# A change to a kernel

A Trainium2 kernel in Tile. Each change is traced through the code before it is run; then its result is given, and at the end why.

## The inputs

From the reference program:

~~~python
D_MODEL = 1024
BATCH = 1
SEQ = 1024
DEPTH = 2
GRID_W = 64
CTX_LEN = 256
N_EVEN = (DEPTH + 1) // 2
N_ODD = DEPTH // 2
EPS = 1e-6
CHUNK = 64
Q_BLOCK = 128
ROPE_THETA = 10000.0
MLSTM_HEADS = 4
MLSTM_DH = 128
MLSTM_W = MLSTM_HEADS * MLSTM_DH
HYENA_W = 512
HYENA_ORDER = 2
HYENA_SHORT = 3
HYENA_EMB = 33
HYENA_BANDS = (HYENA_EMB - 1) // 2
HYENA_FFN = 64
HYENA_NFILT = HYENA_ORDER * 2 * HYENA_W
HYENA_FAST_DECAY = 0.3
HYENA_SLOW_DECAY = 1.5
HYENA_TARGET = 1e-2
GDN_HEADS = 4
GDN_DK = 128
GDN_DV = 128
GDN_CONV = 3
MLA_HEADS = 4
MLA_NOPE = 128
MLA_ROPE = 64
MLA_QK = MLA_NOPE + MLA_ROPE
MLA_V = 128
MLA_Q_RANK = 384
MLA_KV_RANK = 256
D_FF = ((8 * D_MODEL // 3 + 127) // 128) * 128
FFN_CONV = 3
EVEN_LAYOUT = (('mq', MLSTM_W), ('mk', MLSTM_W), ('mv', MLSTM_W), ('mo', MLSTM_W),
               ('mi', 2 * MLSTM_HEADS), ('mf', 2 * MLSTM_HEADS), ('hy', (HYENA_ORDER + 1) * HYENA_W))
EVEN_CTX_STATE = ('mk', 'mv', 'mi', 'mf')
F32 = jnp.float32
~~~

The reference program's inputs, by name, type and shape:

~~~text
x: float32 [1, 1024, 1024]
c: float32 [1, 1024]
ctx: float32 [1, 256, 1024]
c_ctx: float32 [1024]
mod_w: float32 [2, 1024, 6144]
mod_b: float32 [2, 6144]
a_w_in: float32 [1, 1024, 3600]
a_i_bias: float32 [1, 8]
a_f_bias: float32 [1, 8]
a_norm_g: float32 [1, 512]
b_conv_w: float32 [1, 3, 1536]
b_conv_b: float32 [1, 1536]
b_f_w1: float32 [1, 33, 64]
b_f_b1: float32 [1, 64]
b_f_w2: float32 [1, 64, 64]
b_f_b2: float32 [1, 64]
b_f_w3: float32 [1, 64, 64]
b_f_b3: float32 [1, 64]
b_f_w4: float32 [1, 64, 2048]
b_f_freq: float32 [1, 64]
b_d: float32 [1, 2, 512]
ab_w_out: float32 [1, 1024, 1024]
cd_w_in: float32 [1, 1024, 2768]
c_conv_w: float32 [1, 3, 1536]
c_conv_b: float32 [1, 1536]
c_a_log: float32 [1, 2, 4]
c_dt_bias: float32 [1, 2, 4]
c_norm_g: float32 [1, 128]
d_q_norm_g: float32 [1, 384]
d_w_q_up: float32 [1, 384, 768]
d_kv_norm_g: float32 [1, 256]
d_w_kv_up: float32 [1, 256, 1024]
d_qn_g: float32 [1, 192]
d_kn_g: float32 [1, 192]
cd_w_out: float32 [1, 1024, 1024]
ffn_w_up: float32 [2, 1024, 5632]
ffn_conv_w: float32 [2, 3, 5632]
ffn_conv_b: float32 [2, 5632]
ffn_w_down: float32 [2, 2816, 1024]
~~~

## The kernel

This version passes the check below. Parts that the changes do not touch are left out, as marked.

~~~python
from contextlib import ExitStack
import concourse.bass as bass
import concourse.tile as tile
from concourse import mybir
from concourse._compat import with_exitstack
F32 = mybir.dt.float32
F32R = mybir.dt.float32r
I32 = mybir.dt.int32
BF16 = mybir.dt.bfloat16
ACTF = mybir.ActivationFunctionType
ALU = mybir.AluOpType
AX = mybir.AxisListType
PSUM = bass.MemoryType.PSUM
D = 1024
KT = 8
LAT = 1024
CTX = 256
TP = LAT + CTX + 2
C0 = LAT + 1
DFF = 2816
NF = DFF // 128
EPS = 1e-6
LAT_CH = [(0, 512), (512, 512)]
ALL_CH = LAT_CH + [(LAT, CTX + 2)]
class State:
    pass
# ... lines 27 to 42 stand in the diff
    with tc.tile_pool(name=f"mw{layer}", bufs=3, reuse_waits="tile") as wp, \
            tc.tile_pool(name=f"mo{layer}", bufs=1, reuse_waits="tile") as op, \
            tc.tile_pool(name=f"mp{layer}", bufs=1, space=PSUM, reuse_waits="tile") as pp, \
            tc.tile_pool(name=f"mq{layer}", bufs=2, space=PSUM, reuse_waits="tile") as pq:
        for gr in range(3):
            ps = pp.tile([128, 512], F32, tag="mp", name="mp")
            for k in range(KT):
                w = wp.tile([128, 2048], F32, tag="mw", name="mw")
                nc.sync.dma_start(out=w, in_=g.ap["mod_w"][layer, gr, k])
                for c in range(4):
                    nc.tensor.matmul(ps[32 * c:32 * c + 32, :], g.sc[:, k, :], w[:, 512 * c:512 * c + 512],
                                     start=(k == 0), stop=(k == KT - 1), tile_position=(0, 32 * c))
            sb = op.tile([128, 512], F32, tag="mo", name="mo")
            nc.scalar.activation(out=sb, in_=ps, func=ACTF.Copy)
            for b in range(4):
# ... lines 58 to 67 left out
def emit_norm(g, layer, x, which, hhi, hlo, with_ctx):
# ... lines 69 to 71 left out
    with tc.tile_pool(name="nq", bufs=2, reuse_waits="tile") as qp, \
            tc.tile_pool(name="ns", bufs=2, reuse_waits="tile") as sp, \
            tc.tile_pool(name="nps", bufs=2, space=PSUM, reuse_waits="tile") as pp, \
# ... lines 75 to 80 left out
        for c0, n, s in chunks:
            nb = n // 128
            ss = pp.tile([128, 4], F32, tag="nss", name="nss")
            sqs = []
            for k in range(KT):
                sq = qp.tile([128, 512], F32, tag=f"nq{k}", name="nq", bufs=1)
                nc.scalar.activation(out=sq[:, :n], in_=x[:, k, c0:c0 + n], func=ACTF.Square)
                sqs.append(sq)
            for b in range(nb):
                for k in range(KT):
                    nc.tensor.matmul(ss[:, b:b + 1], sqs[k][:, 128 * b:128 * b + 128], g.ones[:, 0:1],
# ... lines 92 to 107 left out
def load_w(g, pool, rawp, src, tag):
# ... lines 109 to 111 left out
    hi = pool.tile([128, 1024], F32R, tag=tag + "h", name=tag + "h")
    lo = pool.tile([128, 1024], F32R, tag=tag + "l", name=tag + "l")
# ... lines 114 to 135 left out
def emit_ffn(g, layer, x, h, with_ctx):
# ... lines 137 to 141 left out
    with tc.tile_pool(name=f"fr{layer}", bufs=2, reuse_waits="tile") as rawp, \
            tc.tile_pool(name=f"fw{layer}", bufs=2, reuse_waits="tile") as wp, \
            tc.tile_pool(name=f"fc{layer}", bufs=1, reuse_waits="tile") as cp, \
# ... lines 145 to 148 left out
        for f in range(NF):
# ... lines 150 to 157 left out
            gate, up = cv
# ... lines 159 to 180 left out
def emit_filters(g):
    nc, tc = g.nc, g.tc
    ap = g.ap
    with ExitStack() as es:
        cp = es.enter_context(tc.tile_pool(name="flc", bufs=1, reuse_waits="tile"))
        rp = es.enter_context(tc.tile_pool(name="flr", bufs=2, reuse_waits="tile"))
# ... lines 187 to 203 left out
        with tc.tile_pool(name="flp", bufs=2, space=PSUM, reuse_waits="tile") as pp:
            for i in range(3):
                ps = pp.tile([64, 1536], F32, tag="flp", name="flp")
                src = featT if i == 0 else hdn
# ... lines 208 to 218 left out
        pp = es.enter_context(tc.tile_pool(name="flq", bufs=8, space=PSUM, reuse_waits="tile"))
# ... lines 220 to 227 left out
        for o in range(2):
            for s in range(2):
# ... lines 230 to 232 left out
                order = list(range(1, nt)) + [0]
                l1r = None
                for ti, t in enumerate(order):
                    if s == 0:
                        q0 = 512 * (t % 2) + t // 2
                        hs = hdn[:, q0:q0 + 509:4]
                    else:
                        hs = hdn[:, LAT + 128 * t:LAT + 128 * t + 128]
# ... lines 241 to 308 left out
def emit_hyena(g):
    nc, tc = g.nc, g.tc
    ap = g.ap
    with ExitStack() as es:
# ... lines 313 to 323 left out
        def bank():
            return pp.tile([128, 512], F32, tag="hyp", name="hyp")
        for hf in range(2):
# ... lines 327 to 333 left out
            for o in range(2):
                wh = cp.tile([128, 2, 4, 2, 256], F32R, tag="wh", name="wh")
                wl = cp.tile([128, 2, 4, 2, 256], F32R, tag="wl", name="wl")
                for jt in range(2):
# ... lines 338 to 360 left out
                    U = rp.tile([128, 4, 2, 256], F32, tag="U", name="U")
# ... lines 362 to 376 left out
                    W = t2.rearrange("p a b c -> p (a b) c")
# ... lines 378 to 398 left out
                else:
                    for cb in range(2):
                        cs = slice(128 * cb, 128 * cb + 128)
# ... lines 402 to 432 left out
        def bank():
            return pp.tile([128, 512], F32, tag="hcp", name="hcp")
        tt = nc.vector.tensor_tensor
# ... lines 436 to 485 left out
def transposes(g, ps, srcs):
    for i, (src, dst) in enumerate(srcs):
        g.nc.tensor.transpose(dst, src, g.ident[:src.shape[0], :src.shape[0]])
# ... lines 489 to 497 left out
def emit_even_in(g, h, m):
# ... lines 499 to 501 left out
    with ExitStack() as es:
        pp = es.enter_context(tc.tile_pool(name="eip", bufs=2, space=PSUM, reuse_waits="tile"))
        pt = es.enter_context(tc.tile_pool(name="eit", bufs=2, space=PSUM, reuse_waits="tile"))
        with tc.tile_pool(name="evw", bufs=1, reuse_waits="tile") as vp:
# ... lines 506 to 528 left out
        for j in range(25):
# ... lines 530 to 534 left out
            elif j < 9:
                dst = (m.kT if j < 5 else m.qT)[:, (j - 1) % 4]
                for a, b, n in ((0, 0, LAT), (LAT, C0, CTX)):
                    nc.scalar.activation(out=dst[:, a:a + n], in_=ps[:, b:b + n], func=ACTF.Copy,
                                         scale=(128 ** -0.5 if j < 5 else 1.0))
# ... lines 540 to 544 left out
            elif j < 21:
# ... lines 546 to 549 left out
                src = [co[:, 512 * (t % 2) + t // 2:512 * (t % 2) + t // 2 + 509:4] for t in range(8)] + \
# ... lines 551 to 566 left out
def emit_mlstm(g, m):
    nc, tc = g.nc, g.tc
    ap = g.ap
    tt = nc.vector.tensor_tensor
    ts = nc.vector.tensor_scalar
    act = nc.scalar.activation
    NC = 10
    with ExitStack() as es:
# ... lines 575 to 579 left out
        ts(maskf, tri, 1.0, 1e30, op0=ALU.subtract, op1=ALU.mult)
# ... lines 581 to 587 left out
        tt(out=selt, in0=selc[:, 0], in1=selc[:, 1], op=ALU.add)
# ... lines 589 to 610 left out
        with tc.tile_pool(name="mlq", bufs=2, space=PSUM, reuse_waits="tile") as pq, \
# ... lines 612 to 631 left out
            for i in range(NC):
                for d in range(2):
# ... lines 634 to 636 left out
                    last = 128 * c + (127 if d == 0 else 0)
# ... lines 638 to 668 left out
        wk = es.enter_context(tc.tile_pool(name="mlw", bufs=2, reuse_waits="tile"))
        hs = B([128, NC, 4, 128], "hs")
# ... lines 671 to 674 left out
        seen = set()
        for i in range(NC):
            for d in range(2):
                c = orders[d][i]
                cs = slice(128 * c, 128 * c + 128)
# ... lines 680 to 685 left out
                Dm = wk.tile([128, 4, 128], F32, tag="Dm", name="Dm")
                for hh in range(4):
                    act(out=Dm[:, hh], in_=R[:, hh], func=ACTF.Exp, bias=cv[:, c, d, hh:hh + 1])
                S = pS.tile([128, 4, 128], F32, tag="S", name="S")
# ... lines 690 to 742 left out
                ss = wk.tile([128, 4], F32, tag="ss", name="ss")
                junk = wk.tile([128, 128], F32, tag="junk", name="junk")
                for hh in range(4):
                    act(out=junk, in_=hs[:, c, hh], func=ACTF.Square, accum_out=ss[:, hh:hh + 1])
                rs = wk.tile([128, 4], F32, tag="rs", name="rs")
# ... lines 748 to 753 left out
                mo = wk.tile([128, 4, 128], F32, tag="mmo", name="mmo")
# ... lines 755 to 758 left out
def emit_out(g, layer, x, wname, with_ctx):
# ... lines 760 to 763 left out
    with tc.tile_pool(name="oum", bufs=1, reuse_waits="tile") as mp, tc.tile_pool(name="our", bufs=2, reuse_waits="tile") as rawp, \
            tc.tile_pool(name="ouw", bufs=2, reuse_waits="tile") as wp, tc.tile_pool(name="oup", bufs=4, space=PSUM, reuse_waits="tile") as pp:
# ... lines 766 to 779 left out
def emit_even(g):
# ... lines 781 to 783 left out
    with ExitStack() as es:
        hs = ExitStack()
        hp = hs.enter_context(tc.tile_pool(name="evh", bufs=1, side="right", reuse_waits="tile"))
        hh = hp.tile([128, KT, TP], F32R, name="hh0")
        hl = hp.tile([128, KT, TP], F32R, name="hl0")
        with tc.tile_pool(name="evx", bufs=1, reuse_waits="tile") as xp:
# ... lines 790 to 807 left out
def log1p_small(nc, pool, out, e, shape, tag):
    tt = nc.vector.tensor_tensor
    ts = nc.vector.tensor_scalar
# ... lines 811 to 813 left out
    ts(z, e, 2.0, None, op0=ALU.add)
    nc.vector.reciprocal(out=z, in_=z)
    tt(out=z, in0=e, in1=z, op=ALU.mult)
    tt(out=w, in0=z, in1=z, op=ALU.mult)
# ... lines 818 to 821 left out
    ts(out, q, 2.0, None, op0=ALU.mult)
def emit_odd_in(g, h, m):
    nc, tc = g.nc, g.tc
    ap = g.ap
    with ExitStack() as es:
        pp = es.enter_context(tc.tile_pool(name="oip", bufs=2, space=PSUM, reuse_waits="tile"))
# ... lines 828 to 833 left out
        def norm_tok(src, n, scale):
            ss = op.tile([128, 10], F32, tag="oss", name="oss")
            rs = op.tile([128, 10], F32, tag="ors", name="ors")
            junk = op.tile([128, 128], F32, tag="ojk", name="ojk")
            for c in range(n):
                nc.scalar.activation(out=junk, in_=src(c), func=ACTF.Square, accum_out=ss[:, c:c + 1])
            nc.vector.tensor_scalar(ss[:, :n], ss[:, :n], EPS, None, op0=ALU.add)
            rsqrt_newton(nc, op, rs[:, :n], ss[:, :n], [128, n], f"on{n}")
            for c in range(n):
                nc.vector.tensor_scalar(src(c), src(c), rs[:, c:c + 1], scale, op0=ALU.mult, op1=ALU.mult)
        for j in range(23):
            lat = 9 <= j < 20
            w = load_w(g, wp, rawp, ap["c_w"][j], "cw")
            ps = pp.tile([128, 1536], F32, tag="oip", name="oip")
            dense(g, ps, w, h, LAT_CH if lat else ALL_CH)
# ... lines 849 to 851 left out
            elif j < 13:
                n = LAT if lat else TP
                nch = 8 if lat else 10
# ... lines 855 to 860 left out
                for b in range(0, nch, 4):
# ... lines 862 to 864 left out
                    nc.scalar.activation(out=qt[:, b:b + nb], in_=pst[:, :nb], func=ACTF.Copy)
                if kind == 1:
                    nc.sync.dma_start(out=g.vtd[:, :, hh].rearrange("c p d -> p c d"), in_=qt)
                    continue
                src = lambda c: qt[:, c]
                norm_tok(src, nch, 1.0 if kind == 0 else 128 ** -0.5)
# ... lines 871 to 873 left out
                for b in range(0, nch, 4):
                    nb = min(4, nch - b)
                    pst = pt.tile([128, 4, 128], F32, tag="oit", name="oit")
                    transposes(g, pst, [(src(b + q), pst[:, q]) for q in range(nb)])
                    nc.scalar.activation(out=dT[:, hh, 128 * b:128 * (b + nb)], in_=pst[:, :nb], func=ACTF.Copy)
            elif j < 17:
                so = op.tile([128, LAT], F32, tag="oco", name="ogo", bufs=2)
                nc.scalar.activation(out=so, in_=ps[:, :LAT], func=ACTF.Silu)
                nc.sync.dma_start(out=g.ggd[:, j - 13], in_=so)
            elif j < 20:
                so = op.tile([128, LAT], F32, tag="oco", name="ogo", bufs=2)
                nc.scalar.activation(out=so, in_=ps[:, :LAT], func=ACTF.Copy)
                nc.sync.dma_start(out=g.lqd[:, j - 17], in_=so)
            else:
                np_ = 128 if j < 22 else 64
                dst = g.lkvd[:, j - 20] if j < 22 else g.lkrd
                so = op.tile([128, TP], F32, tag="oco", name="olo", bufs=2)
# ... lines 891 to 906 stand in the diff
    tt = nc.vector.tensor_tensor
    ts = nc.vector.tensor_scalar
    stt = nc.vector.scalar_tensor_tensor
    act = nc.scalar.activation
    mm = nc.tensor.matmul
    NC = 10
    v4 = lambda t: t.rearrange("p n (a b) -> p n a b", b=4)
    with ExitStack() as es:
        cp = es.enter_context(tc.tile_pool(name="gdc", bufs=1, reuse_waits="tile"))
        B = lambda shape, name, dt=F32: cp.tile(shape, dt, name=name)
        mask = B([128, 2, 128], "gmask", BF16)
        idb = B([128, 128], "gidb", BF16)
        nc.vector.tensor_copy(idb, g.ident)
        gm = B([128, 4, 32], "gm")
        nc.sync.dma_start(out=gm, in_=ap["gmask"])
# ... lines 922 to 924 left out
        ngg = B([128, 1], "ngg")
        nc.sync.dma_start(out=ngg, in_=ap["c_ng"])
# ... lines 927 to 929 left out
        ngc, eg, neg, kdw, egl = [B([128, NC, 8], "gq" + str(i)) for i in range(5)]
        pos = {c: i for i, c in enumerate(sum(GDN_GROUPS, []))}
        with tc.tile_pool(name="gdt", bufs=1, reuse_waits="tile") as tp, \
                tc.tile_pool(name="gdq", bufs=2, space=PSUM, reuse_waits="tile") as pq:
            T = lambda shape, name, dt=F32: tp.tile(shape, dt, name=name)
# ... lines 935 to 941 left out
            ts(maskf, tri, 1.0, 1e30, op0=ALU.subtract, op1=ALU.mult)
            nc.vector.tensor_copy(mask, maskf)
            selt = T([64, 4], "gselt")
            nc.vector.tensor_reduce(
                out=selt, in_=g.ident[0:64, 0:64].rearrange("p (a q b) -> p b a q", a=2, b=4)[:, :, :, 0:3],
                op=ALU.add, axis=AX.XY)
            nc.vector.tensor_copy(sel, selt[:, :, None].to_broadcast([64, 4, 128]))
# ... lines 949 to 956 left out
            act(out=e, in_=e, func=ACTF.Exp, scale=-1.0)
            log1p_small(nc, tp, sp, e, [128, NC, 8], "gl")
            stt(out=sp, in0=gcol[:, :, 32:40], scalar=0.0, in1=sp, op0=ALU.max, op1=ALU.add)
            stt(out=lv, in0=v4(sp), scalar=-1.0, in1=v4(ea[:, None, :].to_broadcast([128, NC, 8])),
                op0=ALU.mult, op1=ALU.mult)
            pb = pq.tile([128, 2, NC, 2, 4], F32, tag="gdq", name="gpb")
            for d in range(2):
                mm(pb[:, 0, :, d], tri[:, d], lv[:, :, d], start=True, stop=True)
            mm(pb[:, 1], g.ones, lv, start=True, stop=True)
            gc = T([128, NC, 8], "ggc")
            act(out=v4(gc), in_=pb[:, 0], func=ACTF.Copy)
            act(out=v4(egl), in_=pb[:, 1], func=ACTF.Copy)
            ts(ngc, gc, -1.0, None, op0=ALU.mult)
            tt(out=kdw, in0=egl, in1=gc, op=ALU.subtract)
            act(out=kdw, in_=kdw, func=ACTF.Exp)
            act(out=egl, in_=egl, func=ACTF.Exp)
            act(out=eg, in_=gc, func=ACTF.Exp)
            ts(neg, eg, -1.0, None, op0=ALU.mult)
            part = T([128, NC, 8], "gpart", BF16)
            for q in range(3):
                nc.vector.tensor_copy(part, gc)
                nc.vector.tensor_copy(lq[:, :, :, q], v4(part))
                if q < 2:
                    tt(out=v4(gc), in0=v4(gc), in1=lq[:, :, :, q], op=ALU.subtract)
            for c in range(NC):
# ... lines 982 to 988 stand in the diff
        sk = es.enter_context(tc.tile_pool(name="gdk", bufs=2, reuse_waits="tile"))
        pp = es.enter_context(tc.tile_pool(name="gdp", bufs=8, space=PSUM, reuse_waits="tile"))
        def bank(n=128):
# ... lines 992 to 1003 stand in the diff
                Dm = []
                for d in range(2):
                    R = bank()
                    mm(R, idb, mask[:, d, None, :].to_broadcast([128, 4, 128]), start=True, stop=False)
                    for hh in range(4):
                        mm(R[:, hh], sel[32 * d:32 * d + 12, hh], gr[32 * d:32 * d + 12, cs], start=False, stop=(hh == 3))
                    D = wk.tile([128, 4, 128], F32, tag=f"gD{d}", name="gD")
# ... lines 1011 to 1022 stand in the diff
                        mm(Q[:, hh], m.kT[:, hh, cs], m.qT[:, hh, cs], start=True, stop=True)
                    for d in range(2):
# ... lines 1025 to 1031 stand in the diff
            if n < 16:
                nc.gpsimd.memset(bt, 0.0)
                nc.gpsimd.memset(Ad, 0.0)
            p0 = pos[cl[0]]
            for d in range(2):
                nc.gpsimd.tensor_copy(bt[:, 16 * d:16 * d + n].rearrange("p (c h) -> p c h", h=4),
# ... lines 1038 to 1056 stand in the diff
            tt(out=AX_, in0=AX_, in1=BX.rearrange("p b s -> p s b")[:, :, :, None].to_broadcast([128, 16, 2, 16]), op=ALU.mult)
            nc.gpsimd.memset(TX, 0.0)
            for bl in range(2):
                nc.vector.tensor_copy(fl4(TX)[:, 16 * bl:16 * bl + 496:33], BX[:, bl])
            for s in range(1, 16):
                o = pd[:, :, :s, :s]
# ... lines 1063 to 1070 stand in the diff
            Ut = W([128, 2, 16, 32], "Ut")
            for d in range(2):
                tt(out=Lt[:, d, 0:n].rearrange("p m (b k) -> p m b k", b=2),
                   in0=Td[:, :, 16 * d:16 * d + n].rearrange("p k m -> p m k")[:, :, None, :].to_broadcast([128, n, 2, 16]),
                   in1=gm[:, 1].rearrange("p (b k) -> p b k", b=2)[:, None].to_broadcast([128, n, 2, 16]), op=ALU.mult)
                nc.vector.transpose(out=flat(Ut[:, d, 0:n]), in_=flat(Lt[:, d, 0:n]))
            Tm = [Lt[:, 0], Ut[:, 1]]
# ... lines 1078 to 1084 stand in the diff
                U = bank(32)
                for i in range(n):
                    for q in range(4):
                        mm(U[q4(q), i], Ao[q4(q), d, i], Tm[d][q4(q), i], start=True, stop=True, tile_position=(32 * q, 32 * q))
                act(out=Us[:, d, 0:n], in_=U[:, 0:n], func=ACTF.Copy)
                yield 1
            for d in range(2):
                Z = bank(32)
                for i in range(n):
                    for q in range(4):
                        mm(Z[q4(q), i], Us[q4(q), d, i], Vm[d][q4(q), i], start=True, stop=True, tile_position=(32 * q, 32 * q))
                tt(out=Vm[d][:, 0:n], in0=Vm[d][:, 0:n], in1=Z[:, 0:n], op=ALU.subtract)
                nc.vector.transpose(out=flat(Tm[d][:, 0:n]), in_=flat(Vm[d][:, 0:n]))
                for q in range(4):
                    act(out=Vf[q4(q), d, 0:n, q4(q)], in_=Vm[d][q4(q), 0:n], func=ACTF.Copy)
                yield 1
            Us = W([128, 2, 16, 32], "Us")
            pairs = [((0, 1), (2, 3)), ((3, 2), (1, 0))]
            for d in range(2):
# ... lines 1104 to 1110 stand in the diff
            T2 = W([128, 16, 64], "tm")
            for d in range(2):
                Z = bank(32)
                for a, b in pairs[d]:
                    for i in range(n):
                        mm(Z[q4(a), i], Us[q4(b), d, i], Vm[d][q4(b), i], start=True, stop=True, tile_position=(32 * b, 32 * a))
                    ts(Vf[q4(a), d, 0:n, q4(b)], Z[q4(a), 0:n], -1.0, None, op0=ALU.mult)
                a, b = pairs[d][0]
                ra = slice(64 * d, 64 * d + 64)
                nc.gpsimd.memset(T2[ra, 0:n], 0.0)
                Zt = bank(32)
                for i in range(n):
                    mm(Zt[q4(b), i], Vm[d][q4(b), i], Us[q4(b), d, i], start=True, stop=True, tile_position=(32 * b, 32 * b))
                loc = lambda q: q4(q % 2)
                ts(T2[q4(b), 0:n, loc(a)], Zt[q4(b), 0:n], -1.0, None, op0=ALU.mult)
                for q in (a, b):
                    nc.gpsimd.tensor_copy(T2[q4(q), 0:n, loc(q)], Tm[d][q4(q), 0:n])
                yield 1
            U2 = W([128, 16, 64], "Ac")
            for d in range(2):
                ra, rb = slice(64 * d, 64 * d + 64), slice(64 - 64 * d, 128 - 64 * d)
# ... lines 1132 to 1138 stand in the diff
                    Z = bank(64)
                    for i in range(8):
                        mm(Z[ra, i], U2[rb, j + i], Vf[rb, d, j + i, rb], start=True, stop=True, tile_position=(64 - 64 * d, 64 * d))
                    ts(Vf[ra, d, j:j + 8, rb], Z[ra], -1.0, None, op0=ALU.mult)
# ... lines 1143 to 1149 stand in the diff
            def fetch(c):
                k = sk.tile([128, 4, 128], F32, tag=f"k{d}", name="k")
                nc.sync.dma_start(out=k, in_=g.ktd[c])
# ... lines 1153 to 1260 stand in the diff
    tt = nc.vector.tensor_tensor
    ts = nc.vector.tensor_scalar
    stt = nc.vector.scalar_tensor_tensor
    act = nc.scalar.activation
    with ExitStack() as es:
        cp = es.enter_context(tc.tile_pool(name="mac", bufs=1, reuse_waits="tile"))
        B = lambda shape, name, dt=F32: cp.tile(shape, dt, name=name)
        qtok = B([128, 8, 4, 128], "qtok")
        qrt = B([128, 8, 4, 64], "qrt")
        ktok = B([128, 10, 4, 128], "mktok")
        krt = B([128, 10, 4, 64], "krt")
        vtok = B([128, 10, 4, 128], "mvtok")
        gn = B([128, 2], "mgn")
        nc.sync.dma_start(out=gn, in_=ap["d_gn"])
        with tc.tile_pool(name="map", bufs=1, reuse_waits="tile") as tp, tc.tile_pool(name="maw", bufs=2, reuse_waits="tile") as wk, \
                tc.tile_pool(name="maq", bufs=2, space=PSUM, reuse_waits="tile") as pq, tc.tile_pool(name="mar", bufs=2, space=PSUM, reuse_waits="tile") as pr:
            T = lambda shape, name, dt=F32, tag=None: tp.tile(shape, dt, name=name, tag=tag or name)
# ... lines 1278 to 1280 left out
            for i in range(2):
                nc.sync.dma_start(out=gr[:, i], in_=ap["d_gr"][i:i + 1, :].to_broadcast([128, 64]))
            tabs = T([128, 2, 4, 8, 32], "rtab")
            for i in range(2):
                for t, (f, hf) in enumerate(((0, 0), (1, 1), (1, 0), (0, 1))):
                    tt(out=tabs[:, i, t], in0=cs_[:, f],
                       in1=gr[:, i, None, 32 * hf:32 * hf + 32].to_broadcast([128, 8, 32]), op=ALU.mult)
            gl = T([128, 5], "mgl")
            nc.sync.dma_start(out=gl, in_=ap["d_gl"])
            def latent(src, kt, n, nch, g0, nm):
                x = T([128, kt, n], nm + "x", F32, "latx")
                nc.sync.dma_start(out=x, in_=src)
                hi = T([128, kt, n], nm + "h", F32R, "lath")
                lo = T([128, kt, n], nm + "l", F32R, "latl")
                ss = pr.tile([128, 10], F32, tag="mar", name="mss")
                for k in range(kt):
                    sq = T([128, n], nm + "s", F32, "lats")
                    act(out=sq, in_=x[:, k], func=ACTF.Square)
                    for c in range(nch):
                        nc.tensor.matmul(ss[:, c:c + 1], sq[:, 128 * c:128 * c + 128], g.ones[:, 0:1],
# ... lines 1301 to 1304 left out
                ts(a[:, :nch], ss[:, :nch], 1.0 / (128 * kt), EPS, op0=ALU.mult, op1=ALU.add)
                rsqrt_newton(nc, tp, r[:, :nch], a[:, :nch], [128, nch], nm + "n")
                for k in range(kt):
                    act(out=x[:, k], in_=x[:, k], func=ACTF.Copy, scale=gl[:, g0 + k:g0 + k + 1])
                    split(nc, x[:, k], hi[:, k], lo[:, k])
                return hi, lo, r
            def weights(src, kt, n, nm):
                raw = T([128, kt, n], nm + "r", F32, "wtr")
                nc.sync.dma_start(out=raw, in_=src)
                hi = T([128, kt, n], nm + "h", F32R, "wth")
                lo = T([128, kt, n], nm + "l", F32R, "wtl")
# ... lines 1316 to 1318 left out
                a = wk.tile([128, 4, 32], F32, tag="ra", name="ra")
                b = wk.tile([128, 4, 32], F32, tag="rb", name="rb")
# ... lines 1321 to 1327 left out
            for c in range(8):
# ... lines 1329 to 1337 left out
                ss = wk.tile([128, 2, 4], F32, tag="mss2", name="mss2")
# ... lines 1339 to 1343 left out
                rs = wk.tile([128, 4], F32, tag="mrs2", name="mrs2")
# ... lines 1345 to 1354 left out
            for c in range(10):
# ... lines 1356 to 1358 left out
                sk = wk.tile([128, 64], F32, tag="msk", name="msk")
# ... lines 1360 to 1377 left out
                ss = wk.tile([128, 2, 4], F32, tag="mss2", name="mss2")
# ... lines 1379 to 1381 left out
                rs = wk.tile([128, 4], F32, tag="mrs2", name="mrs2")
# ... lines 1383 to 1386 left out
        wk = es.enter_context(tc.tile_pool(name="mav", bufs=2, reuse_waits="tile"))
        pS = es.enter_context(tc.tile_pool(name="maS", bufs=2, space=PSUM, reuse_waits="tile"))
# ... lines 1389 to 1391 left out
        def prep_k(hh):
# ... lines 1393 to 1399 left out
            for b in range(0, 10, 4):
# ... lines 1401 to 1409 left out
                kd = wk.tile([128, 4, 2, 64], F32, tag="kd2", name="kd2", bufs=1)
# ... lines 1411 to 1436 left out
        def scores(kk, qq, q):
            qs = slice(128 * q, 128 * q + 128)
            S = pS.tile([128, 1536], F32, tag="maS", name="maS")
# ... lines 1440 to 1446 left out
        def softmax(S):
            mx = wk.tile([128, 1], F32, tag="mx", name="mx")
            nc.vector.tensor_reduce(out=mx, in_=S[:, :NK], op=ALU.max, axis=AX.X, negate=True)
            sm = wk.tile([128, 1], F32, tag="sm", name="sm")
# ... lines 1451 to 1458 left out
        def pv(hh, qp):
# ... lines 1460 to 1463 left out
            mo = wk.tile([128, 256], F32, tag="mao", name="mao")
            act(out=mo, in_=po, func=ACTF.Copy)
            nc.sync.dma_start(out=g.mixd[:, 4 + hh, 256 * qp:256 * qp + 256], in_=mo)
        for n, (hh, qp, q) in enumerate(units):
# ... lines 1468 to 1501 left out
def make_state(ctx, tc, ap):
# ... lines 1503 to 1511 left out
    g.sc = cp.tile([128, KT, 32], F32, name="sc")
# ... lines 1513 to 1529 left out
    g.ggd = dp.tile([128, 4, LAT], F32, name="ggd")
# ... lines 1531 to 1533 left out
    g.mixd = dp.tile([128, KT, LAT + CTX], F32, name="mixd")
    g.ktd = dp.tile([10, 128, 4, 128], F32, name="ktd")
    g.vtd = dp.tile([10, 128, 4, 128], F32, name="vtd")
    g.od = dp.tile([8, 128, 4, 128], F32, name="od")
# ... lines 1538 to 1554 left out
    with tc.tile_pool(name="hf0", bufs=1, reuse_waits="tile") as hp:
        hh = hp.tile([128, KT, TP], F32R, name="hh1")
# ... lines 1557 to 1566 left out
def layer_one(g, ctx, out, upto):
    nc, tc = g.nc, g.tc
    emit_mods(g, 1)
    with ExitStack() as es:
        hs = ExitStack()
        hp = hs.enter_context(tc.tile_pool(name="odh", bufs=1, side="right", reuse_waits="tile"))
        hh = hp.tile([128, KT, TP], F32R, name="hh2")
        hl = hp.tile([128, KT, TP], F32R, name="hl2")
        with tc.tile_pool(name="odx", bufs=1, reuse_waits="tile") as xp:
# ... lines 1576 to 1587 left out
    with tc.tile_pool(name="hf1", bufs=1, reuse_waits="tile") as hp:
        hh = hp.tile([128, KT, LAT], F32R, name="hh3")
# ... lines 1590 to 1598 left out
def _hilo(a):
    import numpy as np
    a = np.asarray(a, np.float32)
    hi = _round12(a)
    return np.stack([hi, a - hi])
def _constants():
# ... lines 1605 to 1628 left out
    gm = np.zeros((128, 4, 32), f4)
# ... lines 1630 to 1639 left out
    col = np.tile(np.arange(64), 16).astype(f4)
# ... lines 1641 to 1647 left out
    cs = np.stack([np.cos(ang), np.sin(ang)])
    f = cs.reshape(2, 2, 128, 4, 256).transpose(2, 0, 3, 1, 4)
    c["dft"] = _hilo(f)
    gi = (cs / 1024.0).reshape(2, 256, 4, 2, 128).transpose(4, 0, 2, 3, 1)
# ... lines 1652 to 1654 left out
    cs = np.stack([np.cos(ang), np.sin(ang)])
# ... lines 1656 to 1686 left out
    gates = np.zeros((D, 128), f4)
# ... lines 1688 to 1700 left out
    gates = np.zeros((D, 128), f4)
# ... lines 1702 to 1718 left out
    wk = p["d_w_kv_up"][0].reshape(256, 4, 256)
    wk = np.concatenate([wk[:, :, :128].reshape(256, 512), wk[:, :, 128:].reshape(256, 512)], 1)
# ... lines 1721 to 1739 left out
~~~

## The check

Each version is built for the chip and then run in the instruction-level simulator with its race detector on. The run must end, and the outputs must be finite and agree with the reference within bounds. A version can fail by a data race, a semaphore race, a deadlock, NaN or inf, wrong values, a read of memory that it has not written, or a refusal by the build. The simulator fills memory that was never written with NaN and refuses most reads of bytes that still belong to an earlier tile. Tile gives a tile its slot at its first write; tiles of one tag take their slots in the order in which the code first writes them, while other ready work may be reordered; a deadlock over slots is found when the kernel is built. The race detector takes semaphore waits and drains, with what follows from them, as order. Queue order serves between TensorE's matmuls and transposes, except in the row-tile case below; on another engine it does not order a compute instruction's write after an earlier compute instruction's read, whatever the distance. It also counts as data races, when nothing orders them, two engines on one PSUM bank and 32-partition quadrant, reads included; two matmuls from different row tiles of one tiling mode into one bank and quadrant; and two Pool instructions in which different Q7 cores both read or both write the same 16 partitions, the cores being counted from each operand's start partition. A wait on an engine's compute instruction covers its earlier compute instructions. Most reads of SBUF or PSUM bytes last written under another tensor's name are refused, padding included.

## Change 1, to the kernel above

~~~diff
--- before.py
+++ after.py
@@ -27,16 +27,24 @@
 def split(nc, src, hi, lo):
     nc.scalar.activation(out=hi, in_=src, func=ACTF.Copy)
     nc.vector.tensor_tensor(out=lo, in0=src, in1=hi.bitcast(F32), op=ALU.subtract)
-def rsqrt_newton(nc, pool, out, a, shape, tag):
+def rsqrt_steps(nc, pool, out, a, shape, tag):
     t = pool.tile(shape, F32, tag=tag + "t", name=tag + "t")
     nh = pool.tile(shape, F32, tag=tag + "n", name=tag + "n")
     nc.vector.tensor_scalar(out.bitcast(I32), a.bitcast(I32), 1, None, op0=ALU.logical_shift_right)
+    nc.vector.tensor_scalar(nh, a, -0.5, None, op0=ALU.mult)
+    yield 1
     nc.vector.tensor_scalar(out.bitcast(I32), out.bitcast(I32), -1, 0x5F3759DF, op0=ALU.mult, op1=ALU.add)
-    nc.vector.tensor_scalar(nh, a, -0.5, None, op0=ALU.mult)
+    yield 1
     for _ in range(4):
         nc.vector.tensor_tensor(out=t, in0=out, in1=out, op=ALU.mult)
+        yield 1
         nc.vector.tensor_tensor(out=t, in0=t, in1=nh, op=ALU.mult)
+        yield 1
         nc.vector.scalar_tensor_tensor(out=out, in0=t, scalar=1.5, in1=out, op0=ALU.add, op1=ALU.mult)
+        yield 1
+def rsqrt_newton(nc, pool, out, a, shape, tag):
+    for _ in rsqrt_steps(nc, pool, out, a, shape, tag):
+        pass
 def emit_mods(g, layer):
     nc, tc = g.nc, g.tc
     mt = g.modT[layer]
@@ -891,16 +899,20 @@
                 nc.scalar.activation(out=so[:np_, :], in_=ps[:np_, :TP], func=ACTF.Copy)
                 for a, b, n in segs:
                     nc.sync.dma_start(out=dst[:, a:a + n], in_=so[:np_, b:b + n])
-GDN_REUSE = {(3, 0): (0, 0), (3, 1): (6, 1), (4, 0): (1, 0), (4, 1): (7, 1)}
+GDN_REUSE = {(3, 0): (0, 0), (4, 1): (7, 1)}
 GDN_GROUPS = [[8, 9, 0, 7], [1, 6, 2, 5], [3, 4]]
 SCAN_ORDER = [[8, 9] + list(range(8)), [9, 8] + list(range(7, -1, -1))]
-def weave(main, filler, per=1):
-    live = True
-    for _ in main:
-        for _ in range(per):
-            if live:
-                live = next(filler, None) is not None
-    return live
+def weave(main, filler, rate):
+    credit = 0.0
+    for w in main:
+        credit += w * rate
+        while credit >= 1.0:
+            credit -= 1.0
+            if next(filler, None) is None:
+                credit = -1e9
+def drain(gen):
+    for _ in gen:
+        pass
 def emit_gdn(g, m):
     nc, tc = g.nc, g.tc
     ap = g.ap
@@ -982,7 +994,7 @@
                 pr = pq.tile([64, 128], F32, tag="gdq", name="gpr")
                 nc.tensor.transpose(pr, l64[:, c], g.ident)
                 act(out=gr[:, 128 * c:128 * c + 128], in_=pr, func=ACTF.Copy)
-        ap_ = es.enter_context(tc.tile_pool(name="gdA", bufs=1, reuse_waits="tile"))
+        ap_ = es.enter_context(tc.tile_pool(name="gdA", bufs=2, reuse_waits="tile"))
         vp = es.enter_context(tc.tile_pool(name="gdV", bufs=1, reuse_waits="tile"))
         tp = es.enter_context(tc.tile_pool(name="gdT", bufs=1, reuse_waits="tile"))
         wk = es.enter_context(tc.tile_pool(name="gdw", bufs=1, reuse_waits="tile"))
@@ -992,12 +1004,10 @@
             return pp.tile([128, 512], F32, tag="pb", name="pb").rearrange("p (a b) -> p a b", b=n)
         V, AT = {}, {}
         q4 = lambda q: slice(32 * q, 32 * q + 32)
-        def pre(gi):
+        As, Vs = {}, {}
+        def pre_a(gi):
             cl = GDN_GROUPS[gi]
-            n = 4 * len(cl)
-            A = ap_.tile([128, 2, 16, 128], F32, tag="A", name="A")
-            Vf = vp.tile([128, 2, n, 128], F32, tag=f"V{gi}", name="V")
-            nc.gpsimd.memset(Vf[:, :, 0:n], 0.0)
+            A = As[gi] = ap_.tile([128, 16, 128], F32, tag="A", name="A")
             for ci, c in enumerate(cl):
                 cs = slice(128 * c, 128 * c + 128)
                 hs = slice(4 * ci, 4 * ci + 4)
@@ -1011,12 +1021,10 @@
                     for hh in range(4):
                         act(out=D[:, hh], in_=R[:, hh], func=ACTF.Exp, bias=ngc[:, c, 4 * d + hh:4 * d + hh + 1])
                     Dm.append(D)
+                yield 1
                 K = bank()
                 for hh in range(4):
                     mm(K[:, hh], m.kT[:, hh, cs], m.kT[:, hh, cs], start=True, stop=True)
-                for d in range(2):
-                    tt(out=A[:, d, hs], in0=K, in1=Dm[d], op=ALU.mult)
-                yield 1
                 if c < 8:
                     Q = bank()
                     for hh in range(4):
@@ -1025,7 +1033,15 @@
                         s_ = GDN_REUSE.get((c, d), (c, d))
                         AT[c, d] = tp.tile([128, 4, 128], F32, tag=f"AT{s_[0]}{s_[1]}", name="AT")
                         tt(out=AT[c, d], in0=Q, in1=Dm[d], op=ALU.mult)
-                    yield 1
+                tt(out=Dm[0], in0=Dm[0], in1=Dm[1], op=ALU.add)
+                tt(out=A[:, hs], in0=K, in1=Dm[0], op=ALU.mult)
+                yield 1.5
+        def pre_b(gi):
+            cl = GDN_GROUPS[gi]
+            n = 4 * len(cl)
+            A = As[gi]
+            Vf = vp.tile([128, 2, n, 128], F32, tag=f"V{gi}", name="V")
+            nc.gpsimd.memset(Vf[:, :, 0:n], 0.0)
             W = lambda shape, tag: wk.tile(shape, F32, tag=tag, name=tag)
             bt = W([128, 32], "bt")
             Ad = W([128, 16, 32], "Ad")
@@ -1038,19 +1054,19 @@
                                       bg[:, p0:p0 + len(cl), 4 * d:4 * d + 4])
             BX = W([128, 2, 16], "BX")
             nc.vector.transpose(out=BX.rearrange("p a b -> p (a b)"), in_=bt)
-            Ac = W([128, 2, 16, 32], "Ac")
+            Ac = W([128, 16, 32], "Ac")
             for q in range(4):
-                act(out=Ac[q4(q), :, 0:n], in_=A[q4(q), :, 0:n, q4(q)], func=ACTF.Copy)
+                act(out=Ac[q4(q), 0:n], in_=A[q4(q), 0:n, q4(q)], func=ACTF.Copy)
             flat = lambda t: t.rearrange("p a b -> p (a b)")
             tm = W([128, 2, 16, 32], "tm")
-            nc.vector.transpose(out=flat(tm[:, 1, 0:n]), in_=flat(Ac[:, 1, 0:n]))
-            for d, src in ((0, Ac[:, 0, 0:n]), (1, tm[:, 1, 0:n])):
+            nc.vector.transpose(out=flat(tm[:, 1, 0:n]), in_=flat(Ac[:, 0:n]))
+            for d, src in ((0, Ac[:, 0:n]), (1, tm[:, 1, 0:n])):
                 tt(out=tm[:, d, 0:n], in0=src, in1=gm[:, 0, None, :].to_broadcast([128, n, 32]), op=ALU.mult)
                 tt(out=Ad[:, :, 16 * d:16 * d + n].rearrange("p k m -> p m k"), in0=tm[:, d, 0:n, 0:16],
                    in1=tm[:, d, 0:n, 16:32], op=ALU.add)
             yield 1
-            AX_ = W([128, 16, 2, 16], "AX")
-            TX = W([128, 16, 2, 16], "TX")
+            ATX = W([128, 2, 16, 2, 16], "Us")
+            AX_, TX = ATX[:, 0], ATX[:, 1]
             pd = W([128, 2, 15, 15], "pd")
             fl4 = lambda t: t.rearrange("p a b c -> p (a b c)")
             nc.vector.transpose(out=fl4(AX_), in_=flat(Ad))
@@ -1063,8 +1079,7 @@
                 tt(out=o, in0=AX_[:, s, :, None, 0:s].to_broadcast([128, 2, s, s]),
                    in1=TX[:, 0:s, :, 0:s].rearrange("p k b j -> p b k j"), op=ALU.mult)
                 nc.vector.tensor_reduce(out=TX[:, 0:s, :, s].rearrange("p k b -> p b k"), in_=o, op=ALU.add, axis=AX.X)
-                if s % 5 == 0:
-                    yield 1
+                yield 0.4 + 0.001 * s * s
             Td = W([128, 16, 32], "Ad")
             nc.vector.transpose(out=flat(Td), in_=fl4(TX))
             Lt = W([128, 2, 16, 32], "Lt")
@@ -1078,7 +1093,7 @@
             Vm = [Ut[:, 0], Lt[:, 1]]
             Ao = W([128, 2, 16, 32], "tm")
             for d in range(2):
-                tt(out=Ao[:, d, 0:n], in0=Ac[:, d, 0:n], in1=gm[:, 2 + d, None, :].to_broadcast([128, n, 32]), op=ALU.mult)
+                tt(out=Ao[:, d, 0:n], in0=Ac[:, 0:n], in1=gm[:, 2 + d, None, :].to_broadcast([128, n, 32]), op=ALU.mult)
             yield 1
             Us = W([128, 2, 16, 32], "Us")
             for d in range(2):
@@ -1104,7 +1119,7 @@
                 U = bank(32)
                 for a, b in pairs[d]:
                     for i in range(n):
-                        mm(U[q4(b), i], A[q4(a), d, i, q4(b)], Tm[d][q4(a), i], start=True, stop=True,
+                        mm(U[q4(b), i], A[q4(a), i, q4(b)], Tm[d][q4(a), i], start=True, stop=True,
                            tile_position=(32 * a, 32 * b))
                     act(out=Us[q4(b), d, 0:n], in_=U[q4(b), 0:n], func=ACTF.Copy)
                 yield 1
@@ -1132,7 +1147,7 @@
                 for j in range(0, n, 8):
                     U = bank(64)
                     for i in range(8):
-                        mm(U[rb, i], A[ra, d, j + i, rb], T2[ra, j + i], start=True, stop=True, tile_position=(64 * d, 64 - 64 * d))
+                        mm(U[rb, i], A[ra, j + i, rb], T2[ra, j + i], start=True, stop=True, tile_position=(64 * d, 64 - 64 * d))
                     act(out=U2[rb, j:j + 8], in_=U[rb], func=ACTF.Copy)
                 yield 1
                 for j in range(0, n, 8):
@@ -1143,7 +1158,7 @@
                 for ci, c in enumerate(cl):
                     V[c, d] = Vf[:, d, 4 * ci:4 * ci + 4]
                 yield 1
-        seen = set()
+        sums = {}
         def scan(d):
             S = None
             order = SCAN_ORDER[d]
@@ -1153,108 +1168,124 @@
                 v = sk.tile([128, 4, 128], F32, tag=f"v{d}", name="v")
                 nc.sync.dma_start(out=v, in_=g.vtd[c])
                 return k, v
-            nxt = fetch(order[0])
+            col = lambda t, c, hh: t[:, c, 4 * d + hh:4 * d + hh + 1]
+            def weigh(c, k):
+                for hh in range(4):
+                    act(out=k[:, hh], in_=k[:, hh], func=ACTF.Copy, scale=col(kdw, c, hh))
+                return k
+            k, v = fetch(order[0])
+            kd = weigh(order[0], k)
             for i in range(NC):
                 c = order[i]
                 cs = slice(128 * c, 128 * c + 128)
-                k, v = nxt
+                lat = c < 8
                 if i + 1 < NC:
-                    nxt = fetch(order[i + 1])
-                col = lambda t, hh: t[:, c, 4 * d + hh:4 * d + hh + 1]
-                lat = c < 8
-                last = lat and c in seen
-                if last:
-                    prev = wk.tile([128, 4, 128], F32, tag="prv", name="prv")
-                    nc.sync.dma_start(out=prev, in_=g.od[c])
-                    gg = wk.tile([128, 4, 128], F32, tag="ggl", name="ggl")
-                    nc.sync.dma_start(out=gg, in_=g.ggd[:, :, cs])
-                kd = None
-                if i < NC - 1:
-                    kd = wk.tile([128, 4, 128], F32, tag=f"kd{d}", name="kd")
-                    for hh in range(4):
-                        act(out=kd[:, hh], in_=k[:, hh], func=ACTF.Copy, scale=col(kdw, hh))
+                    kn, vnx = fetch(order[i + 1])
                 if S is not None:
                     kS = bank()
                     for hh in range(4):
                         mm(kS[:, hh], m.kT[:, hh, cs], S[:, hh], start=True, stop=True)
-                    r = wk.tile([128, 4, 128], F32, tag=f"r{d}", name="r")
                     for hh in range(4):
-                        stt(out=r[:, hh], in0=kS[:, hh], scalar=col(neg, hh), in1=v[:, hh], op0=ALU.mult, op1=ALU.add)
-                else:
-                    r = v
+                        stt(out=v[:, hh], in0=kS[:, hh], scalar=col(neg, c, hh), in1=v[:, hh], op0=ALU.mult, op1=ALU.add)
+                yield 1
+                vn = bank()
+                for hh in range(4):
+                    mm(vn[:, hh], V[c, d][:, hh], v[:, hh], start=True, stop=True)
+                vs = wk.tile([128, 4, 128], F32, tag=f"vs{d}", name="vs")
+                act(out=vs, in_=vn, func=ACTF.Copy)
                 if lat:
                     qS = bank()
                     for hh in range(4):
                         mm(qS[:, hh], m.qT[:, hh, cs], S[:, hh], start=True, stop=True)
-                    oi = wk.tile([128, 4, 128], F32, tag=f"oi{d}", name="oi")
-                    for hh in range(4):
-                        act(out=oi[:, hh], in_=qS[:, hh], func=ACTF.Copy, scale=col(eg, hh))
-                yield 1
-                vn = bank()
-                for hh in range(4):
-                    mm(vn[:, hh], V[c, d][:, hh], r[:, hh], start=True, stop=True)
-                vs = wk.tile([128, 4, 128], F32, tag=f"vs{d}", name="vs")
-                act(out=vs, in_=vn, func=ACTF.Copy)
                 yield 1
                 if i < NC - 1:
                     up = bank()
                     for hh in range(4):
                         mm(up[:, hh], kd[:, hh], vs[:, hh], start=True, stop=True)
-                    Sn = sk.tile([128, 4, 128], F32, tag=f"S{d}", name="S")
                     if S is None:
-                        nc.vector.tensor_copy(Sn, up)
+                        S = wk.tile([128, 4, 128], F32, tag=f"S{d}", name="S")
+                        nc.vector.tensor_copy(S, up)
                     else:
                         for hh in range(4):
-                            stt(out=Sn[:, hh], in0=S[:, hh], scalar=col(egl, hh), in1=up[:, hh], op0=ALU.mult, op1=ALU.add)
-                    S = Sn
-                if not lat:
-                    yield 2
-                    continue
-                oa = bank()
+                            stt(out=S[:, hh], in0=S[:, hh], scalar=col(egl, c, hh), in1=up[:, hh], op0=ALU.mult, op1=ALU.add)
+                if lat:
+                    oa = bank()
+                    for hh in range(4):
+                        mm(oa[:, hh], AT[c, d][:, hh], vs[:, hh], start=True, stop=True)
+                    oi = wk.tile([128, 4, 128], F32, tag=f"oi{d}", name="oi")
+                    for hh in range(4):
+                        act(out=oi[:, hh], in_=qS[:, hh], func=ACTF.Copy, scale=col(eg, c, hh))
+                    tt(out=oi, in0=oa, in1=oi, op=ALU.add)
+                    if i < 6:
+                        nc.sync.dma_start(out=g.od[c], in_=oi)
+                    else:
+                        nc.gpsimd.tensor_tensor(out=sums[i][:, d], in0=sums[i][:, d], in1=oi, op=ALU.add)
+                if i < NC - 1:
+                    k, v = kn, vnx
+                    if i < NC - 2:
+                        kd = weigh(order[i + 1], k)
+                yield 2
+        sc = [scan(0), scan(1)]
+        gates = []
+        def step(i):
+            for _ in range(3):
+                for d in range(2):
+                    next(sc[d])
+                    yield 1
+            if i >= 5 and i < NC - 1:
+                sm = sums[i + 1] = wk.tile([128, 2, 4, 128], F32, tag=("Lt", "Ut", "Us", "tm")[i - 5], name="sm")
+                for d in range(2):
+                    nc.sync.dma_start(out=sm[:, d], in_=g.od[SCAN_ORDER[d][i + 1]])
+        def scans(lo, hi):
+            for i in range(lo, hi):
+                yield from step(i)
+        def finish(i):
+            sm = sums[i]
+            ss = wk.tile([128, 8], F32, tag="gss", name="gss")
+            rs = wk.tile([128, 8], F32, tag="grs", name="grs")
+            junk = wk.tile([128, 128], F32, tag="gjk", name="gjk")
+            for d in range(2):
                 for hh in range(4):
-                    mm(oa[:, hh], AT[c, d][:, hh], vs[:, hh], start=True, stop=True)
-                tt(out=oi, in0=oa, in1=oi, op=ALU.add)
-                if not last:
-                    seen.add(c)
-                    nc.sync.dma_start(out=g.od[c], in_=oi)
-                    yield 2
-                    continue
-                tt(out=oi, in0=prev, in1=oi, op=ALU.add)
-                ss = wk.tile([128, 4], F32, tag="gss", name="gss")
-                rs = wk.tile([128, 4], F32, tag="grs", name="grs")
-                junk = wk.tile([128, 128], F32, tag="gjk", name="gjk")
-                for hh in range(4):
-                    act(out=junk, in_=oi[:, hh], func=ACTF.Square, accum_out=ss[:, hh:hh + 1])
-                yield 2
-                ts(ss, ss, 1.0 / 128, EPS, op0=ALU.mult, op1=ALU.add)
-                rsqrt_newton(nc, wk, rs, ss, [128, 4], "grq")
-                tt(out=oi, in0=oi, in1=rs[:, :, None].to_broadcast([128, 4, 128]), op=ALU.mult)
+                    act(out=junk, in_=sm[:, d, hh], func=ACTF.Square, accum_out=ss[:, 4 * d + hh:4 * d + hh + 1])
+                yield 1
+            ts(ss, ss, 1.0 / 128, EPS, op0=ALU.mult, op1=ALU.add)
+            yield from rsqrt_steps(nc, wk, rs, ss, [128, 8], "grq")
+            for d in range(2):
+                c = SCAN_ORDER[d][i]
+                cs = slice(128 * c, 128 * c + 128)
+                tt(out=sm[:, d], in0=sm[:, d], in1=rs[:, 4 * d:4 * d + 4, None].to_broadcast([128, 4, 128]), op=ALU.mult)
+                yield 1
                 oT = bank()
-                transposes(g, oT, [(oi[:, hh], oT[:, hh]) for hh in range(4)])
-                mo = prev
-                stt(out=mo, in0=oT, scalar=ngg, in1=gg, op0=ALU.mult, op1=ALU.mult)
-                nc.sync.dma_start(out=g.mixd[:, 0:4, cs], in_=mo)
-        sc = [scan(0), scan(1)]
-        def scans(steps):
-            left = [steps, steps]
-            while any(left):
-                for d in range(2):
-                    if left[d]:
-                        r = next(sc[d], None)
-                        if r is None:
-                            left[d] = 0
-                        elif r == 2:
-                            left[d] -= 1
-                        yield 1
-        for _ in pre(0):
-            pass
-        for gi, steps in ((1, 3), (2, 2)):
-            f = scans(steps)
-            weave(pre(gi), f)
-            for _ in f:
-                pass
-        for _ in scans(NC):
-            pass
+                transposes(g, oT, [(sm[:, d, hh], oT[:, hh]) for hh in range(4)])
+                yield 1
+                gt = gates[c // 4][:, :, c % 4]
+                stt(out=gt, in0=oT, scalar=ngg, in1=gt, op0=ALU.mult, op1=ALU.mult)
+                nc.sync.dma_start(out=g.mixd[:, 0:4, cs], in_=gt)
+                yield 1
+        def chain(*gens):
+            for x in gens:
+                yield from x
+        drain(pre_a(0))
+        f = pre_a(1)
+        weave(pre_b(0), f, 0.25)
+        drain(f)
+        f = chain(scans(0, 3), pre_a(2))
+        weave(pre_b(1), f, 0.6)
+        drain(f)
+        f = scans(3, 5)
+        weave(pre_b(2), f, 0.35)
+        drain(f)
+        for q in range(2):
+            gt = ap_.tile([128, 4, 4, 128], F32, tag="A", name="gt")
+            nc.sync.dma_start(out=gt, in_=g.ggd[:, :, 512 * q:512 * q + 512])
+            gates.append(gt)
+        drain(scans(5, 7))
+        f = finish(6)
+        for i in range(7, NC):
+            weave(step(i), f, 4)
+            drain(f)
+            f = finish(i)
+        drain(f)
 def emit_mla(g):
     nc, tc = g.nc, g.tc
     ap = g.ap
~~~

### Trace

1. Hunks in order.
 - `rsqrt_newton` becomes the generator `rsqrt_steps` plus a wrapper; `nh` is computed one instruction earlier.
 - `GDN_REUSE` loses two entries, so tags AT31 and AT40 are new. `weave` takes a rate; `drain` is new.
 - Pool gdA goes to `bufs=2`. `pre` splits into `pre_a` (A, AT) and `pre_b` (inverse V). A shrinks from [128,2,16,128] to [128,16,128], and one A serves both directions through `Dm[0]+Dm[1]`.
 - Ac loses its direction axis; AX and TX become halves of `ATX` under tag Us; the `Ao`, U and 64-wide matmuls index the shared A or Ac.
 - `scan` works in place on k, v and S; qS moves to phase two; prv, ggl, kd and r disappear.
 - New: `sums` under tags Lt, Ut, Us, tm; a Pool add; `finish`; `gates` under tag A; a new driver.

2. `rsqrt_steps`. `nh` reads `a`; `out` is another tile (rs against ss, r against a). Moving it changes nothing. The wrapper exhausts the generator, so other callers still issue every instruction.

3. Is the shared A right? `maskf` is (tri-1)*1e30, so Exp gives 0 outside each direction's triangle. `tt(out=Dm[0], in0=Dm[0], in1=Dm[1])` therefore leaves each off-diagonal entry exact and doubles the diagonal, provided the triangles are complementary. AT is written from `Dm[d]` earlier in the code than this add, so Tile orders the overwrite after those reads. A takes one PSUM operand (K) and one SBUF operand, which is legal.

4. Who reads the opposite triangle or the diagonal?
 - The 16-wide solve reads `AX_[:, s, :, None, 0:s]`. After the transpose of Ad this is entry (j, s) with j<s, so it is strictly upper; for d=1 the source is the transpose of Ac, so it is the lower triangle of A. The extra entries are multiplied by `gm[:, 0]`, whose contents are left out, before the two column halves are added into Ad.
 - `Ao` uses `gm[:, 2 + d]`, whose contents are left out. Its per-direction index on a [128,4,32] constant fits one off-diagonal 16-block per direction, but no printed line proves it.
 - At 32 width, d=0 reads `A[q4(0), i, q4(1)]` and (2,3), both upper; d=1 reads (3,2) and (1,0), both lower.
 - At 64 width, d=0 takes rows 0:64, columns 64:128; d=1 takes the mirror.
 The values match, apart from the unprinted masks in `gm`.

5. Unwritten bytes for the last group: n=8. A is written at hs 0:4 and 4:8; Ac copies 0:n; the 32-wide loops use i<n and the 64-wide loop has j=0 only. `bt` and `Ad` are zeroed for n<16. Nothing past n is read.

6. ATX under tag Us. ATX is 2*16*2*16*4 = 4096 bytes, equal to Us. Its last read is `nc.vector.transpose(out=flat(Td), in_=fl4(TX))`, which stands before `Us = W(...)`. AX_ is fully written by the transpose of Ad, and TX by the memset. The halves do not overlap, and each half is contiguous for `fl4`. Closed.

7. A slots, 8 KiB each, two. A0 from `pre_a(0)`; A1 is filled while `pre_b(0)` reads A0; A2 is first written in `chain(scans(0, 3), pre_a(2))`, in the `drain(f)` that follows `pre_b(1)`, after all A0 reads were emitted. The two gates are 4*4*128*4 = 8192 bytes and come after `pre_b(2)` has run to its end, since `for w in main` exhausts it. No later slot is needed by an earlier reader.

8. AT reuse. AT[3,0] takes the slot of AT[0,0], and AT[4,1] that of AT[7,1]. SCAN_ORDER[0][2]=0 and SCAN_ORDER[1][2]=7, both used in step 2, which `scans(0,3)` emits before `pre_a(2)` starts. No cycle arises. The dropped reuse pairs get their own tags.

9. Scan trips.
 - Each trip has yields 1, 1, 2, and `step` calls `next` three times per direction, 30 calls in each direction, so no StopIteration escapes.
 - i=0: c=8/9, S is None, v feeds vn directly, S is created from `up`. Group 0 is ready.
 - i=3 uses c=1/6 and i=4 uses 2/5: group 1, filled by `pre_b(1)`. i=5 and 6 use 3/4 and 4/3: group 2, filled by `pre_b(2)`.
 - kd: `weigh(order[i + 1], k)` at the end of trip i<8 serves trips 1 to 8; trip 9 has no update.

10. In-place hazards. S is read by kS in phase one and by qS in phase two; the `stt(out=S[:, hh]...)` comes in phase three. Tile records both reads, so the vector write waits for them. k is scaled in place before `up` reads it; v is overwritten by r before vn reads it. With two slots, fetch i+1 needs trip i-1's k and v, whose last reads were `up` and vn of that trip. No deadlock.

11. PSUM: qS is held across a phase in both scans (two banks), oT across one yield in `finish`. Everything else printed is consumed before its yield. Eight banks under tag pb leave room; qS's reader, the `act` into `oi`, needs none of `up`, `oa` and vs of its own trip.

12. `sums`. At the end of step 5, tag Lt loads od[4] and od[3]; these were written at i=5 by scan 1 (order 9,8,7,6,5,4) and scan 0. i=7 loads 5/2, i=8 loads 6/1, i=9 loads 7/0, all stored at i<6. Each tile is 2*4*128*4 = 4096 bytes, the size of its tag. Each load is emitted at the end of the step before its use. g.od is a Tile DRAM tile, so store-before-load is tracked; the Trainium skill's DMA page says only a completion wait orders two DMAs, and Tile supplies that wait.

13. The Pool add takes three SBUF operands starting at partition 0; oi is an SBUF tile, so the no-PSUM rule holds. Is there a core clash with T2's Pool writes at partition 64 in tag tm? For the adds of step 9, the DMA load of sums[9] stands between them: it waits for T2's accessors, and the add waits for that load. The adds of steps 6 to 8 depend on V through oi and the loaded od chunks, and V on the matmuls that read T2.

14. `finish`. 2 + 14 + 6 = 22 yields against 24 credits, then `drain(f)`. finish(6) starts after step 6's adds; finish(9) is drained last. c covers 4,3,5,2,6,1,7,0 once each. `gates[c // 4][:, :, c % 4]` is tokens 512q+128(c%4), matching ggd. The in-place stt has one PSUM input.

15. The gate load: `out=gt` is [128,4,4,128] while `g.ggd[:, :, 512 * q:512 * q + 512]` is [128,4,512]. The element counts and order agree. Would the builder demand equal shapes? `act(out=dT[:, hh, 128 * b:128 * (b + nb)], in_=pst[:, :nb])` shows that ACT accepts differing shapes; no printed DMA shows it. This stays an open risk.

16. Space: +4 KiB for two AT tags. Against it go AX and TX (4), prv and ggl (4), kd (4), r (4), and S from 8 to 4; A is level. The total falls.

17. Weighing: data flow, slots and orders close. The riskiest new access is the shared A in both directions, closed by the block indices, with gm 0, 2 and 3 unprinted. The other remaining doubt is the gate DMA's shape. The forecast is a pass.

Verdict before the run: it passes the check (chance of passing: 82 in 100).

### Result

The version passed the check.

## Why change 1 passed

A near version produced NaN or inf:

~~~text
NonfiniteError: od_90 has 65536 nan elements, 100%
~~~

From that version to this one:

~~~diff
--- before.py
+++ after.py
@@ -1229,12 +1229,12 @@
         gates = []
         def step(i):
+            for _ in range(3):
+                for d in range(2):
+                    next(sc[d])
+                    yield 1
             if i >= 5 and i < NC - 1:
                 sm = sums[i + 1] = wk.tile([128, 2, 4, 128], F32, tag=("Lt", "Ut", "Us", "tm")[i - 5], name="sm")
                 for d in range(2):
                     nc.sync.dma_start(out=sm[:, d], in_=g.od[SCAN_ORDER[d][i + 1]])
-            for _ in range(3):
-                for d in range(2):
-                    next(sc[d])
-                    yield 1
         def scans(lo, hi):
             for i in range(lo, hi):
~~~

The place that could most easily break is the first prefetch into `sums`. `SCAN_ORDER[0][6]` is 4 and `SCAN_ORDER[1][6]` is 3. od[4] is stored only by scan 1 at i=5, and od[3] only by scan 0 at i=5, both through `if i < 6: nc.sync.dma_start(out=g.od[c], in_=oi)`. In this version the three `next(sc[d])` rounds precede `if i >= 5 and i < NC - 1`, so both stores stand in the code before the loads. Tile, which generates the semaphores, can then order store before load.

The near version issues the loads first in step 5, before either store exists in the code, so no read-after-write dependence is there to track. The load then reads DRAM that nothing has written, which the simulator holds as NaN. The message fits: 65536 = 128·4·128 is one chunk of `g.od`, 100% NaN. It names no instruction; the likely one is the d=0 load of od[4]. The od[3] load has the same fault.

Only that trip is exposed: chunks 5/2 are stored at i=4, 6/1 at i=3 and 7/0 at i=2, before the start of steps 6, 7 and 8. The rule comes from the code's order and the check's NaN fill. What the near version would read on a chip is not run.

The trace in hindsight. The forecast was right. Step 12 decided it: "At the end of step 5" places the loads of od[4] and od[3] after their stores at i=5, which is what the near version undoes. The last step nevertheless ranked the shared A as riskiest.

Step 5 is false in "Nothing past n is read": `in_=flat(Ad)` and `in_=bt` read whole tiles; the memsets, which that step itself names, make this safe.

Step 4 rests on the contents of `gm`, which are left out, and step 3 on complementary triangles, also unprinted. The pass settles both, and the gate DMA's shape doubt of step 15, for the simulator.

To carry over. When a prefetch of a DRAM buffer is placed around a loop body that also stores to it, list for the first trip which step stores each chunk and check that the store stands earlier in the code than the load; Tile can only order a read after a write that the code has already issued.
